# A change to a kernel

A Trainium2 kernel in raw Bass. Each change is traced through the code before it is run; then its result is given, and at the end why.

## The inputs

From the reference program:

~~~python
D_MODEL = 1024
BATCH = 1
SEQ = 512
DEPTH = 1
DEC_BATCH = 8
DEC_SEQ = 8
PAST_LEN = 2048
PAGE_SIZE = 128
N_HEADS = 8
N_KV = 2
HPG = N_HEADS // N_KV
HEAD_DIM = 64
ATTN_WIDTH = N_HEADS * HEAD_DIM
POOL_WIDTH = D_MODEL - ATTN_WIDTH
POOL_WINDOWS = (2, 4, 8, 16)
N_POOL_GROUPS = len(POOL_WINDOWS)
POOL_GROUP = POOL_WIDTH // N_POOL_GROUPS
POOL_HIST = max(POOL_WINDOWS) - 1
BLK = 64
N_SELECT = 16
WINDOW = 512
CMP_HIDDEN = 2 * HEAD_DIM
D_FF = 4 * D_MODEL
Q_BLOCK = 128
KV_WIDTH = N_KV * 2 * HEAD_DIM
PROJ_WIDTH = ATTN_WIDTH + 3 * KV_WIDTH + 3 * N_HEADS + POOL_WIDTH
SPLITS = (ATTN_WIDTH, ATTN_WIDTH + KV_WIDTH, ATTN_WIDTH + 2 * KV_WIDTH,
          ATTN_WIDTH + 3 * KV_WIDTH, ATTN_WIDTH + 3 * KV_WIDTH + 3 * N_HEADS)
BLOCKS_PER_PAGE = PAGE_SIZE // BLK
SCALE = HEAD_DIM ** -0.5
FORCE_SCORE = float(HPG + 1)
NORM_EPS = 1e-6
NEG = -1e30
kernel_name = "hymba_nsa_poolformer_decoder_step"
_drawn_inputs = setup_inputs
def setup_inputs(seed: int = 0) -> dict:
    key = jax.random.key(seed)
    ks = jax.random.split(key, 20)
    n_pages = PAST_LEN // PAGE_SIZE
    n_used = DEC_BATCH * n_pages
    n_pool = n_used + n_used // 4
    wk = min(WINDOW, PAST_LEN)
    nrm = lambda k, shape, scale=1.0: scale * jax.random.normal(k, shape, jnp.float32)
    page_table = jax.random.permutation(ks[0], n_pool)[:n_used].reshape(DEC_BATCH, n_pages).astype(jnp.int32)
    return {
        "x_prompt": nrm(ks[1], (BATCH, SEQ, D_MODEL)),
        "x_sample": nrm(ks[2], (DEC_BATCH, DEC_SEQ, D_MODEL)),
        "cache_cmp": nrm(ks[3], (DEPTH, n_pool, PAGE_SIZE, N_KV, 2, HEAD_DIM)),
        "cache_slc": nrm(ks[4], (DEPTH, n_pool, PAGE_SIZE, N_KV, 2, HEAD_DIM)),
        "state_win": nrm(ks[5], (DEPTH, DEC_BATCH, wk, N_KV, 2, HEAD_DIM)),
        "state_pool": nrm(ks[6], (DEPTH, DEC_BATCH, POOL_HIST, POOL_WIDTH)),
        "page_table": page_table,
        "g_attn": 1.0 + nrm(ks[7], (DEPTH, D_MODEL), 0.05),
        "w_in": nrm(ks[8], (DEPTH, D_MODEL, PROJ_WIDTH), D_MODEL ** -0.5),
        "cmp_pe": nrm(ks[9], (DEPTH, BLK, 2, HEAD_DIM), 0.1),
        "cmp_w1": nrm(ks[10], (DEPTH, 2, BLK, HEAD_DIM, CMP_HIDDEN), (BLK * HEAD_DIM) ** -0.5),
        "cmp_w2": nrm(ks[11], (DEPTH, 2, CMP_HIDDEN, HEAD_DIM), (2.0 / CMP_HIDDEN) ** 0.5),
        "w_pool": nrm(ks[12], (DEPTH, N_POOL_GROUPS, POOL_GROUP, POOL_GROUP), POOL_GROUP ** -0.5),
        "pool_scale": 1.0 + nrm(ks[13], (DEPTH, POOL_WIDTH), 0.1),
        "w_out": nrm(ks[14], (DEPTH, D_MODEL, D_MODEL), D_MODEL ** -0.5),
        "g_mlp": 1.0 + nrm(ks[15], (DEPTH, D_MODEL), 0.05),
        "w_up": nrm(ks[16], (DEPTH, D_MODEL, D_FF), D_MODEL ** -0.5),
        "w_down": nrm(ks[17], (DEPTH, D_FF, D_MODEL), D_FF ** -0.5),
        "g_final": 1.0 + nrm(ks[18], (D_MODEL,), 0.05),
    }
def setup_inputs(seed=0):
    import zlib
    import numpy as np
    out = dict(_drawn_inputs(seed))
    spreads = {}
    factors = {}
    for name, (base, spread) in spreads.items():
        noise = np.random.default_rng([zlib.crc32(name.encode()), seed]).standard_normal(out[name].shape)
        drawn = base * np.exp(spread * noise) if base else spread * noise
        out[name] = __import__('jax').numpy.asarray(drawn.astype(out[name].dtype))
    for name, factor in factors.items():
        out[name] = (out[name] * factor).astype(out[name].dtype)
    return out
~~~

## The kernel

This version passes the check below. Parts that the changes do not touch are left out, as marked.

~~~python
from contextlib import ExitStack
import concourse.bass as bass
from concourse import mybir
import numpy as np
ALU = mybir.AluOpType
ACT = mybir.ActivationFunctionType
AX = mybir.AxisListType
F32 = mybir.dt.float32
F32R = mybir.dt.float32r
BF16 = mybir.dt.bfloat16
I32 = mybir.dt.int32
U32 = mybir.dt.uint32
P = 128
D = 1024
KT_D = D // P
SEQ = 512
# ... lines 17 to 19 left out
TOK = SEQ + NS
HALF = TOK // 2
PTILES = SEQ // P
# ... lines 23 to 26 left out
HD = 64
NKV = 2
HPG = 4
NH = NKV * HPG
KV = NKV * 2 * HD
BLK = 64
NBLK = PAST // BLK
PBLK = SEQ // BLK
# ... lines 35 to 42 left out
UEXT = HIST + SEQ
# ... lines 44 to 46 left out
SCALE = HD ** -0.5
EPS = 1e-6
NEG = -1e30
FORCE = 5.0
Q0, KV0, GL0, U0, PROJ = 0, 512, 1280, 1304, 1816
ROWW = GL0 + 24 - KV0
CHUNK_L = 8
CHUNKS = BLK // CHUNK_L
RING = 4
CHUNKF = CHUNK_L * KV
QUAD = 4
SLOTF = 5 * QUAD * KV
# ... lines 59 to 70 stand in the diff
    t["cmpm"] = (dist >= 0).astype(float).reshape(P, -1)
    t["slopes"] = np.broadcast_to(2.0 ** -(np.arange(NH) + 1.0), (P, NH))
    t["corr"] = np.stack([np.broadcast_to(w / np.minimum(w, np.arange(16) + 1.0), (P, 16)) for w in POOLW],
                         1).reshape(P, -1)
    t["spread8"] = (p[:, None] == np.arange(64)[None] % 8).astype(float)
    t["hmask"] = (p[:, None] // 8 == np.arange(NH)[None]).astype(float)
    t["page4"] = (p[:, None] // 32 == np.arange(4)[None]).astype(float)
    t["page64"] = (p[:, None] // 2 == np.arange(64)[None]).astype(float)
    t["stack17"] = (p[:, None] % 32 == np.arange(17)[None]).astype(float)
    t["quad"] = (p % 32)[:, None].astype(float)
    t["chunk"] = ((p % 2) * CHUNKS)[:, None] + np.arange(CHUNKS)[None] * 1.0
    seq, g, h, tt = p // 64, (p // 32) % 2, (p // 8) % 4, p % 8
    head = g * HPG + h
    slope = 2.0 ** -(head + 1.0)
    end = 64 * (np.arange(NBLK) + 1) - 1
    t["s_cmp"] = -slope[:, None] * (PAST + tt[:, None] - end[None])
    same = (seq[:, None] == seq[None]) & (g[:, None] == g[None]) & (tt[:, None] == tt[None])
    t["headsum"] = same.astype(float)
    t["headrow"] = (head[:, None] == np.arange(NH)[None]).astype(float)
    tok = np.arange(NS)
    pair = np.arange(NB_SEQ // 2)
    d = tt[:, None, None] - (tok % 8)[None, None]
    ok = ((2 * pair[None, :, None] + seq[:, None, None]) == (tok // 8)[None, None]) & (d >= 0)
    t["s_new"] = np.where(ok, -slope[:, None, None] * d, NEG).reshape(P, -1)
    sel = np.zeros((P, len(pair), P))
    for a in pair:
        sel[(2 * a + seq) * 8 + tt, a, p] = 1.0
    t["tokrow"] = sel.reshape(P, -1)
    small = {k: np.ascontiguousarray(v, dtype=np.float32) for k, v in t.items()}
    big = {}
    pos = (np.arange(4)[:, None, None] * 512 + 4 * p[None, None, :] + np.arange(4)[None, :, None]).reshape(-1)
    big["s_slc"] = -slope[:, None] * (PAST + tt[:, None] - pos[None])
    r = (4 * p[None, :] + np.arange(4)[:, None]).reshape(-1)
    dw = WINDOW + tt[:, None] - r[None]
    big["s_win"] = np.where((dw >= 0) & (dw < WINDOW), -slope[:, None] * dw, NEG)
    i = np.arange(NBLK)
    big["before"] = np.broadcast_to((i[None, :] < i[:, None]).astype(float).reshape(1, -1), (P, NBLK * NBLK))
    big = {k: np.ascontiguousarray(v, dtype=np.float32) for k, v in big.items()}
    return small, big
def columns(t):
    at, out = 0, {}
# ... lines 112 to 117 left out
def view(v, *shape):
    if len(shape) == 1:
        return v
    names = "abcd"[:len(shape)]
    return v.rearrange(f"p ({' '.join(names)}) -> p {' '.join(names)}", **dict(zip(names, shape)))
LOW = KT_D * (ROWW + HPG * P)
# ... lines 124 to 129 left out
    at, out = start, {}
# ... lines 131 to 134 left out
def addresses():
    small, _ = tables()
    cw = columns(small)[1]
    core, low = stack(0, (("consts", cw), ("hT", KT_D * TOK), ("mixT", KT_D * TOK), ("small", 160), ("cols", 20),
                          ("zeros", 320), ("ones", P)))
    attention, zone = stack(low + LOW, (("rowsT", TILES * ROWW), ("qT", HPG * TOK), ("kT", 2 * TOK),
                                        ("kcT", NB_SEQ * NBLK + PBLK), ("vcw", (NB_SEQ + 1) * P), ("w2", 2 * HD),
                                        ("peT", BLK), ("gates", TILES * 24), ("grow", 12), ("tab", NB_SEQ * PAGES),
# ... lines 143 to 145 left out
    def sb(name, at, shape, dt=F32):
        return nc.alloc_sbuf_tensor_at(name, shape, dt, offset=SBUF0 + 4 * at)
    return sb
def place(nc, ctx, m):
    sb, a = placer(nc), addresses()
    small, _ = tables()
    m.ccols, cw = columns(small)
    m.consts = sb("consts", a["consts"], [P, cw])
    m.hT = sb("hT", a["hT"], [P, KT_D, TOK])
    m.mixT = sb("mixT", a["mixT"], [P, KT_D, TOK])
    m.small = sb("small", a["small"], [P, 160])
    m.cols = sb("cols", a["cols"], [P, 20])
    m.zeros = sb("zeros", a["zeros"], [1, 640], BF16)
    m.ones = sb("ones", a["ones"], [P, P])
    m.low = sb("low", a["low"], [P, LOW])
# ... lines 161 to 167 stand in the diff
    m.x = sb("px", zone, [P, TILES, D])
    m.xh = sb("pxh", zone + 5120, [P, KT_D, TOK], F32R)
    m.xl = sb("pxl", a["mixT"], [P, KT_D, TOK], F32R)
    m.rows_h = [sb("rows_ah", low, [P, KT_D, RA], F32R), sb("rows_bh", low + 6144, [P, KT_D, RB], F32R)]
    m.rows_l = [sb("rows_al", low + 3072, [P, KT_D, RA], F32R), sb("rows_bl", zone + 9728, [P, KT_D, RB], F32R)]
    m.rows_raw = [sb("rows_araw", zone + 12992, [P, KT_D, RA]), sb("rows_braw", zone + 16064, [P, KT_D, RB])]
# ... lines 174 to 185 left out
    m.rb = sb("prb", a["kT"], [P, TOK])
    m.tf = sb("tab_f", a["kT"] + TOK, [P, P])
    m.t2 = sb("tab_g", a["kT"] + TOK + P, [P, P])
    m.colrows = sb("colrows", a["kT"] + TOK + 2 * P, [20, P])
    m.diag = sb("diag", a["qT"], [P, TILES, P])
def place_attention(nc, m):
    sb, a = placer(nc), addresses()
# ... lines 193 to 195 left out
    m.qT = sb("qT", a["qT"], [P, HPG, TOK])
    m.kT = sb("kT", a["kT"], [P, 2, TOK])
# ... lines 198 to 201 left out
    m.w2 = sb("w2", a["w2"], [P, 2, HD])
    m.peT = sb("peT", a["peT"], [P, BLK])
    m.gates = sb("gates", a["gates"], [P, TILES, 24])
# ... lines 205 to 209 left out
    def at(a, *shape):
        n = int(np.prod(shape))
        return view(m.low[:, a:a + n] if a < LOW else m.zone[:, a - LOW:a - LOW + n], *shape)
# ... lines 213 to 221 left out
    m.w1h = [sb(f"w1h{s}", z + WORK - LOW + 2048 * s, [P, CHUNK_L, HID], F32R) for s in range(2)]
    m.w1l = [sb(f"w1l{s}", z + WORK - LOW + 2048 * s + 1024, [P, CHUNK_L, HID], F32R) for s in range(2)]
    m.pe_in = at(WORK + 10240, P)
    m.hx = at(LOW + 1088, 2, 2, NB_SEQ * NBLK + PBLK)
    m.ht = at(LOW, 2, 2, NB_SEQ * NBLK + PBLK)
    m.slot = [at(SLOTF * s + (s // 2) * (LOW - 2 * SLOTF), 5, QUAD, KV) for s in range(4)]
# ... lines 228 to 234 stand in the diff
    m.spT = [at(w + 1536 + 512 * s, 512) for s in range(3)]
    m.spX = at(w + 3072, 384)
    m.big = at(w + 3456, bw)
    m.qs = at(w + 7040, NB_SEQ * HD)
    m.imp, m.selb = at(w + 7552, 32), at(w + 7584, 32)
    m.o_sb = at(w + 7616, P)
    m.sp = [at(w + 7744, 2720), m.rowsT[:, 0:4, :].rearrange("p a b -> p (a b)")[:, 0:2720]]
    m.skT = [m.kT[:, s, 0:SEQ] for s in range(2)] + m.spT[0:2]
    m.gt, m.eq = (m.qT[:, 2 * s:2 * s + 2, 0:SEQ].rearrange("p c (a b) -> p c a b", b=NBLK) for s in range(2))
def place_mlp(nc, m):
    sb, a = placer(nc), addresses()
    at, _ = stack(a["low"] + LOW, (("xh", KT_D * TOK), ("xl", KT_D * TOK), ("wh", 4 * KT_D * P), ("wl", 4 * KT_D * P),
                                   ("ah", KT_D * TOK), ("al", KT_D * TOK), ("tmp", 4 * TOK), ("norm", 2 * TOK)))
# ... lines 248 to 256 left out
def const(m, name):
    a, n = m.ccols[name]
    return m.consts[:, a:a + n]
def bigconst(m, name):
    a, n = m.bcols[name]
    return m.big[:, a:a + n]
def keys(m, i, br, n=P):
# ... lines 264 to 271 stand in the diff
    eng.indirect_dma_start(m.slot[2 * (n % 2) + e][:, x, :, :].rearrange("p q c -> p (q c)"), None, cache,
                           bass.IndirectOffsetOnAxis(ap=m.idx_slc[:, at:at + 1], axis=0))\
       .then_inc(sems.slc_in[n % 2][x], 16)
def load_window(eng, m, s, b, sems):
    eng.dma_start(m.slot[s][:, 4, :, :].rearrange("p q c -> p (q c)"),
                  m.state_win[0, b].rearrange("(p q) g c d -> p (q g c d)", q=QUAD)).then_inc(sems.win_in[s // 2], 16)
def project(nc, m, sems, sem):
    pb = m.pb
    ident = const(m, "ident")
# ... lines 281 to 301 left out
    ss, rstd = m.small[:, 0:TILES], m.small[:, 8:8 + TILES]
    var = m.small[:, 16:16 + TILES]
    ga, psc = m.cols[:, 0:8], m.cols[:, 16:20]
    pgc = m.small[:, 56:58]
    pgs = m.small[:, 64:96]
    first = lambda i: 0 if i < PTILES else NS
    NU = 8
    def raw_unit(u):
        if u < 4:
            return m.u_raw[:, :, PG * u:PG * u + PG]
        return m.q_raw.rearrange("p k (g j d) -> p k j g d", g=NKV, j=HPG)[:, :, u - 4]
    def slot_unit(slots, u):
        v = slots[u % 4][:, :, :]
        return v if u < 4 else v.rearrange("p k (g d) -> p k g d", g=NKV)
    def half(v, hf):
        return v[:, HALF * hf:HALF * hf + HALF]
    def on_sync(sp):
        sp.dma_start(m.consts[:, 0:P], m.c_small[:, 0:P]).then_inc(ident_in, 16)
# ... lines 320 to 326 left out
        for c, (a, b) in enumerate(((KV0, KV0 + RA), (KV0 + RA, U0))):
# ... lines 328 to 330 left out
            if c == 0:
                sp.dma_start(m.consts[:, P:], m.c_small[:, P:]).then_inc(sems.const_in, 16)
        sp.dma_start(m.tab[:, :], m.page_table.rearrange("(o b) n -> o (b n)", o=1).broadcast_to([P, P]))\
# ... lines 334 to 355 left out
        cgd = lambda v: v.rearrange("p (c g d) -> p g c d", c=2, g=NKV)
        for i in range(PTILES):
            for br, po in ((1, m.o_pslc), (2, m.o_pwin)):
                for g in range(NKV):
                    sp.dma_start(po[0, 0, P * i:P * i + P, g], cgd(m.rowsT[:, i, KV * br:KV * br + KV])[:, g])\
                      .then_inc(states_out, 16)
        for g in range(NKV):
# ... lines 363 to 373 left out
    def on_gpsimd(pool):
        pool.memset(m.zeros[:, :], 0.0).then_inc(sems.cleared, 1)
        pool.memset(m.ones[:, :], 1.0).then_inc(sems.cleared, 1)
# ... lines 377 to 382 left out
    def on_scalar(act):
# ... lines 384 to 402 left out
        def keep_rows(i):
# ... lines 404 to 407 left out
            act.activation(m.rowsT[0:n, i, KV:2 * KV].rearrange("p (c g d) -> p g c d", c=2, g=NKV)[:, 0],
# ... lines 409 to 445 left out
        act.activation(m.gates[:, 0:PTILES, :], m.rowsT[:, 0:PTILES, 3 * KV:ROWW], ACT.Exp, scale=-1.0)\
           .then_inc(gate_step, 1)
        act.activation(m.gates[0:NS, PTILES, :], m.rowsT[0:NS, PTILES, 3 * KV:ROWW], ACT.Exp, scale=-1.0)\
# ... lines 449 to 460 left out
    def on_vector(dve):
# ... lines 462 to 475 left out
        def keep_rows(i):
# ... lines 477 to 479 left out
            gcd = lambda br: m.rowsT[0:n, i, KV * br:KV * br + KV].rearrange("p (c g d) -> p g c d", c=2, g=NKV)
            dve.tensor_scalar(gcd(1)[:, 1], src[lo:P, 0:P].rearrange("p (c d) -> p c d", c=2), f, None, ALU.mult)
            dve.tensor_scalar(gcd(2), src[lo:P, P:P + KV].rearrange("p (g c d) -> p g c d", g=NKV, c=2), f, None,
# ... lines 483 to 485 left out
        def keep_u(u):
# ... lines 487 to 489 left out
            dve.tensor_tensor(m.uT[:, u, HIST + HALF:UEXT], b[:, 0:SEQ - HALF], m.rb[:, HALF:SEQ], ALU.mult)
            dve.tensor_tensor(m.uT[:, u, UEXT:UW].rearrange("p (b r) -> p b r", b=NB_SEQ)[:, :, HIST:USAM],
                              b[:, SEQ - HALF:HALF].rearrange("p (b t) -> p b t", b=NB_SEQ),
                              m.rb[:, SEQ:TOK].rearrange("p (b t) -> p b t", b=NB_SEQ), ALU.mult)\
               .then_inc(tile_kept, 1)
        def keep_q(u):
            dve.wait_ge(unit_mm, u + 1)
            for hf in range(2):
                last = dve.scalar_tensor_tensor(out=half(m.qT[:, u - 4, :], hf),
# ... lines 499 to 501 left out
        def mix(gi, steps):
# ... lines 503 to 506 left out
            while s < w:
                if steps:
                    dve.wait_ge(pool_step, steps)
                dve.tensor_tensor(dst[:, 2 * s - 1:UW], src[:, 2 * s - 1:UW], src[:, s - 1:UW - s], ALU.add)\
# ... lines 511 to 515 left out
            dve.tensor_tensor(src[:, HIST:HIST + 16], src[:, HIST:HIST + 16],
                              const(m, "corr")[:, 16 * gi:16 * gi + 16], ALU.mult).then_inc(pool_step, 1)
# ... lines 518 to 520 left out
            dve.scalar_tensor_tensor(out=m.dT[:, gi, 0:SEQ], in0=src[:, HIST:UEXT], scalar=1.0 / w,
                                     in1=m.uT[:, gi, HIST:UEXT], op0=ALU.mult, op1=ALU.subtract)\
               .then_inc(pool_step, 1)
            dve.scalar_tensor_tensor(out=m.dT[:, gi, SEQ:TOK].rearrange("p (b t) -> p b t", b=NB_SEQ),
# ... lines 525 to 549 left out
        dve.tensor_scalar(var, ss, 1.0 / D, EPS, ALU.mult, ALU.add).then_inc(norm_step, 1)
        dve.wait_ge(norm_step, STD)
        dve.reciprocal(rstd, rstd).then_inc(norm_step, 1)
# ... lines 553 to 564 left out
        dve.tensor_tensor(t2.rearrange("p (a k) -> p a k", k=4), tf.rearrange("p (a k) -> p a k", k=4),
                          const(m, "page4").unsqueeze(1).broadcast_to([P, 32, 4]), ALU.mult).then_inc(idx_step, 1)
        dve.wait_ge(idx_step, 2)
        dve.tensor_reduce(pgs, t2.rearrange("p (a k) -> p a k", k=4), AX.X, ALU.add).then_inc(idx_step, 1)
        dve.wait_ge(idx_step, 3)
        dve.tensor_scalar(m.idx_slc[:, :], pgs, 32.0, const(m, "quad"), ALU.mult, ALU.add).then_inc(idx_step, 1)
        dve.tensor_tensor(t2.rearrange("p (a k) -> p a k", k=64), tf.rearrange("p (a k) -> p a k", k=64),
                          const(m, "page64").unsqueeze(1).broadcast_to([P, 2, 64]), ALU.mult).then_inc(idx_step, 1)
        dve.wait_ge(idx_step, 5)
        dve.tensor_reduce(pgc, t2.rearrange("p (a k) -> p a k", k=64), AX.X, ALU.add).then_inc(idx_step, 1)
        dve.wait_ge(idx_step, 6)
        dve.scalar_tensor_tensor(out=m.idx_cmp[:, :, :], in0=pgc.unsqueeze(2).broadcast_to([P, 2, CHUNKS]),
                                 scalar=2.0 * CHUNKS,
                                 in1=const(m, "chunk").unsqueeze(1).broadcast_to([P, 2, CHUNKS]),
                                 op0=ALU.mult, op1=ALU.add).then_inc(idx_step, 1)
        dve.wait_ge(rb_step, RB_SUMMED)
        dve.tensor_copy(m.rb[:, 0:SEQ], pb[0][:, :])
        dve.tensor_copy(m.rb[:, SEQ:TOK], pb[1][:, 0:NS]).then_inc(rb_step, 1)
# ... lines 583 to 612 left out
        dve.tensor_scalar(m.gates[:, 0:PTILES, :], m.gates[:, 0:PTILES, :], 1.0, None, ALU.add).then_inc(gate_step, 1)
# ... lines 614 to 617 left out
        dve.reciprocal(m.gates[0:NS, PTILES, :], m.gates[0:NS, PTILES, :]).then_inc(gate_step, 1)
# ... lines 619 to 712 left out
def load_chunk(eng, m, sems, ck):
    cache = m.cache_cmp.rearrange("l n (h k q) g c d -> (l n h k) (q g c d)", h=2, k=CHUNKS)
    for hf in range(2):
        eng.indirect_dma_start(m.raw[ck % 2][:, hf, :], None, cache,
                               bass.IndirectOffsetOnAxis(ap=m.idx_cmp[:, hf, ck:ck + 1], axis=0))\
           .then_inc(sems.raw_in[ck % 2], 16)
def load_w1(eng, m, sems, ck):
    for c in range(2):
        eng.dma_start(m.w1[ck % 2][HD * c:HD * c + HD, :, :],
                      m.cmp_w1[0, c, CHUNK_L * ck:CHUNK_L * ck + CHUNK_L].rearrange("l d h -> d l h"))\
           .then_inc(sems.w1_in[ck % 2], 16)
def compress(nc, m, sems, sem):
    pb = m.pb
    ident = const(m, "ident")
# ... lines 727 to 759 left out
    def on_scalar(act):
# ... lines 761 to 770 left out
        for br in range(2):
            act.wait_ge(kt_turned, br + 1)
            act.activation(m.kT[:, br, 0:SEQ], pb[5 + br][:, :], ACT.Copy, scale=-1.0).then_inc(kt_kept, 1)
        act.wait_ge(kt_turned, 3)
        act.activation(m.kT[:, :, SEQ:TOK], pb[7][:, 0:2 * NS].rearrange("p (b t) -> p b t", b=2), ACT.Copy)\
# ... lines 776 to 812 left out
    def on_vector(dve):
# ... lines 814 to 832 left out
        for c in range(2):
# ... lines 834 to 836 left out
            dve.scalar_tensor_tensor(out=m.ht[:, c], in0=m.ht[:, c], scalar=1 / GELU_K, in1=m.hx[:, c],
                                     op0=ALU.add, op1=ALU.mult).then_inc(gelu, 1)
        for c in range(2):
            dve.wait_ge(gtanh, c + 1)
            dve.scalar_tensor_tensor(out=m.hx[:, c], in0=m.ht[:, c], scalar=1.0, in1=m.hx[:, c], op0=ALU.add,
# ... lines 842 to 851 left out
    def on_tensor(pe):
# ... lines 853 to 870 left out
        for c in range(2):
            pe.matmul(pb[2 + c][:, 0:P], m.zeros[0:1, 0:P], m.zeros[0:1, P:2 * P], start=True, stop=True)
        def turn(u):
# ... lines 874 to 883 left out
            for q in range(2):
                for hg in range(4):
                    at = KV * (2 * (u % CU) + q) + P * (hg % 2)
                    for r in range(2):
                        half = slice(64 * r, 64 * r + 64)
# ... lines 889 to 892 left out
        def hidden(u):
            ck = u // CU
            half = [slice(HD * c, HD * c + HD) for c in range(2)]
# ... lines 896 to 909 left out
        def hidden_prompt(ck):
            for a in range(CHUNK_L):
                l, j = CHUNK_L * ck + a, a % 4
                for c in range(2):
                    half = slice(HD * c, HD * c + HD)
                    last = pe.matmul(pb[2 + c][32 * j:32 * j + 17, 0:P], m.blkp[half, l, :],
                                     m.w1[ck % 2][half, a, :], start=False, stop=False, skip_group_check=True,
                                     tile_position=(HD * c, 32 * j))
# ... lines 918 to 920 left out
        for u in range(UNITS + 1):
# ... lines 922 to 927 left out
            if u == UNITS - 1:
                pe.wait_ge(phid, PSUM_KEPT)
                for c in range(2):
                    last = pe.matmul(pb[3][:, 256 + 17 * c:273 + 17 * c], m.p16[c], const(m, "stack17"),
# ... lines 932 to 935 left out
        for g in range(2):
            last = pe.matmul(pb[0][HD * g:HD * g + HD, 0:NBT + PBLK], m.w2[:, 0, :], m.hx[:, 0, g, :],
# ... lines 938 to 940 left out
        for b in range(NB_SEQ + 1):
            n = NBLK if b < NB_SEQ else PBLK
            for g in range(2):
                last = pe.matmul(pb[1 + b // 4][0:n, P * (b % 4) + HD * g:P * (b % 4) + HD * g + HD],
                                 m.hx[:, 1, g, NBLK * b:NBLK * b + n], m.w2[:, 1, :], start=True, stop=True)
            if b in (3, 7, 8):
                last.then_inc(kc_mm, 1)
    return on_sync, on_gpsimd, on_scalar, on_vector, on_tensor
# ... lines 949 to 955 stand in the diff
    kc_ready, c_scored, c_step, c_exp, c_ready, c_turned, ct_ready = (
        sem("kc_ready"), sem("c_scored"), sem("c_step"), sem("c_exp"), sem("c_ready"),
        sem("c_turned"), sem("ct_ready"))
    U = 2 * PTILES
    AHEAD = 4
    tile = lambda v: PTILES - 1 - (v % U) // 2
    width = lambda v: P * (tile(v) + 1)
    branch = lambda v: v % 2
    nm = lambda v: m.small[:, 2 * (v % 4):2 * (v % 4) + 2]
    su = lambda v: m.small[:, 8 + 2 * (v % 4):8 + 2 * (v % 4) + 2]
    cst, csum = m.small[:, 32:64], m.small[:, 64:96]
    heads = [P, PTILES, NH, PBLK]
    cc4 = m.cc.rearrange("p (i h n) -> p i h n", i=PTILES, h=NH)
    KC0 = NB_SEQ * NBLK
    def per_head(v):
        return v.rearrange("p (i h) -> p i h", h=NH)
    with nc.Block() as block:
        @block.sync
        def _(sp):
            for b in range(4):
                load_window(sp, m, b, b, sems)
        @block.gpsimd
        def _(pool):
            pool.memset(m.kc2, 0.0).then_inc(sems.cleared, 1)
# ... lines 980 to 988 stand in the diff
        @block.scalar
# ... lines 990 to 997 stand in the diff
                act.wait_ge(p_turned, j * U + (v + 1))
                act.activation(m.cpT[v % 2][:, 1, 0:width(v)], pb[5][:, 0:width(v)], ACT.Copy).then_inc(kept_act, 1)
            def body(j, last):
                for u in range(U):
                    if not last or u + 1 < U:
                        keep_turned(j, u + 1)
                    if u == U - 1:
                        act.wait_ge(o_done, j + 1)
                        act.activation(m.mixT[:, j, 0:SEQ], pb[6][:, :],
                                       ACT.Copy).then_inc(o_kept, 1)
                    if not last or u + AHEAD < U:
                        exponent(j, u + AHEAD)
            exponent(0, 0)
            act.wait_ge(c_step, 3)
            act.activation(m.cc, m.cc, ACT.Exp).then_inc(c_exp, 1)
            act.wait_ge(c_scored, 2)
            act.activation(m.vrep[0:64, :], pb[6][0:64, 0:P], ACT.Copy).then_inc(ct_ready, 1)
            exponent(0, 1)
            for v in range(2, AHEAD):
                exponent(0, v)
            keep_turned(0, 0)
            for j in range(HPG):
# ... lines 1020 to 1051 stand in the diff
            def body(j, last):
                for u in range(U):
                    if not last or u + 1 < U:
                        keep_turned(j, u + 1)
                    if not last or u + AHEAD < U:
# ... lines 1057 to 1064 stand in the diff
                last = dve.tensor_copy(m.kc2[a:a + HD, PBLK * g:PBLK * g + PBLK], m.kcT[a:a + HD, KC0:KC0 + PBLK])
            last.then_inc(kc_ready, 1)
# ... lines 1067 to 1073 stand in the diff
            for g in range(2):
                c = cc4[:, :, HPG * g:HPG * g + HPG, :]
                last = dve.tensor_tensor(c, c, pb[7][:, 0:256].rearrange("p (i j g n) -> p g i j n", i=PTILES, j=HPG,
                                                                         g=2)[:, g], ALU.add)
            last.then_inc(c_step, 1)
            dve.wait_ge(c_step, 1)
            dve.tensor_reduce(per_head(cst), cc4, AX.X, ALU.max).then_inc(c_step, 1)
            dve.wait_ge(c_step, 2)
            dve.tensor_tensor(cc4, cc4, per_head(cst).unsqueeze(3).broadcast_to(heads), ALU.subtract)\
# ... lines 1083 to 1085 left out
            dve.tensor_tensor(cc4, cc4, const(m, "cmpm").rearrange("p (i n) -> p i n", n=PBLK).unsqueeze(2)
                              .broadcast_to(heads), ALU.mult).then_inc(c_step, 1)
            dve.wait_ge(c_step, 4)
            dve.tensor_reduce(per_head(csum), cc4, AX.X, ALU.add).then_inc(c_step, 1)
# ... lines 1090 to 1093 left out
            dve.reciprocal(csum, csum).then_inc(c_step, 1)
            sums(0, 2)
            dve.wait_ge(c_step, 7)
            dve.tensor_tensor(per_head(csum), per_head(csum), m.gates[:, 0:PTILES, 0:NH], ALU.mult)\
# ... lines 1098 to 1100 left out
            dve.tensor_tensor(cc4, cc4, per_head(csum).unsqueeze(3).broadcast_to(heads), ALU.mult)\
# ... lines 1102 to 1108 left out
            heads_first = [64, HPG, NKV, HD]
            dve.tensor_tensor(m.vst[0:64].rearrange("p j (g d) -> p j g d", g=NKV),
                              m.vrep[0:64, :].rearrange("p (g d) -> p g d", g=NKV).unsqueeze(1).broadcast_to(heads_first),
                              const(m, "hmask")[0:64, :].rearrange("p (g j) -> p j g", g=NKV).unsqueeze(3)
                              .broadcast_to(heads_first), ALU.mult).then_inc(vst_staged, 1)
            for j in range(HPG):
                body(j, j == HPG - 1)
        @block.tensor
# ... lines 1117 to 1128 stand in the diff
                if v >= 1:
                    pe.wait_ge(kept_dve, j * U + v)
                    pe.wait_ge(kept_act, j * U + v)
                n = tile(v) + 1
                for g in range(2):
                    for k in range(n):
                        to = 64 * (n * g + k)
                        for h in range(2):
                            half = slice(64 * h, 64 * h + 64)
                            last = pe.transpose(pb[4 + h][:, to:to + 64], m.cp[v % 4][half, g, P * k:P * k + P],
                                                ident[half, half])
                last.then_inc(p_turned, 1)
            def values(j, u):
                i, br = tile(u), branch(u)
                pe.wait_ge(kept_dve, j * U + (u + 1))
                pe.wait_ge(kept_act, j * U + (u + 1))
                if u == 0:
                    if j:
                        pe.wait_ge(o_kept, j)
                out = lambda g: pb[6][HD * g:HD * g + HD, P * i:P * i + P]
                for k in range(i + 1):
                    for g in range(2):
                        last = pe.matmul(out(g), values_at(m, k, br)[:, HD * g:HD * g + HD],
                                         m.cpT[u % 2][:, :, 64 * ((i + 1) * g + k):64 * ((i + 1) * g + k) + 64],
                                         start=(br == 0 and k == 0), stop=False,
                                         skip_group_check=True)
                if br == 1:
                    for g in range(2):
                        last = pe.matmul(out(g), m.vst[0:64, j, HD * g:HD * g + HD], m.ccT[0:64, P * i:P * i + P],
                                         start=False, stop=True, skip_group_check=True)
                if u == U - 1:
# ... lines 1160 to 1168 stand in the diff
            scores(0, 1)
            pe.wait_ge(kc_ready, 1)
            for i in range(PTILES):
                for j in range(HPG):
                    a = 64 * i + 16 * j
                    last = pe.matmul(pb[7][:, a:a + 16], m.qT[:, j, P * i:P * i + P], m.kc2, start=True, stop=True)
            last.then_inc(c_scored, 1)
            pe.matmul(pb[6][0:64, 0:P], const(m, "spread8")[0:PBLK, :], m.vc[0:PBLK, NB_SEQ, :], start=True, stop=True)\
              .then_inc(c_scored, 1)
            for v in range(2, AHEAD):
# ... lines 1179 to 1184 left out
            pe.wait_ge(vst_staged, 1)
            for j in range(HPG):
                body(j, j == HPG - 1)
def sample(nc, m, sems, sem):
    pb = m.pb
    ident = const(m, "ident")
# ... lines 1191 to 1196 left out
    c_step, c_exp, p_cmp, imp_mm, sel_step, selb_ready, pre_ready = (
        sem("sc_step"), sem("sc_exp"), sem("p_cmp"), sem("imp_mm"), sem("sel_step"), sem("selb_ready"),
        sem("s_pre_ready"))
    rank, win_summed, summed, mx_ready, exped = sem("rank"), sem("win_summed"), sem("s_summed"), sem("mx_ready"), sem("s_exped")
    p_turned, pt_act, pt_dve, v_done = sem("s_p_turned"), sem("pt_act"), sem("pt_dve"), sem("v_done")
    f_step, o_step, merged, o_turned, o_kept = (
        sem("f_step"), sem("o_step"), sem("merged"), sem("so_turned"), sem("so_kept"))
    sm = m.small
# ... lines 1205 to 1211 left out
    ORDER = (0, 4, 1, 2, 3)
    X = len(ORDER)
    UN = 2 * X
    VN = X + 1
# ... lines 1216 to 1218 left out
    def pack(eng, n, u):
        x, e = ORDER[u // 2], u % 2
        if e == 0 or PACKER[u - 1] != PACKER[u]:
            if x < 4:
                eng.wait_ge(sems.slc_in[n % 2][x], 32 * (n // 2 + 1))
            else:
                eng.wait_ge(sems.win_in[n % 2], 32 * (n // 2 + 1))
        if UN * n + u >= 3:
            eng.wait_ge(k_turned, UN * n + u - 2)
        dst = m.kst[(UN * n + u) % 3].rearrange("p (a d) -> p a d", d=HD)
        src = m.slot[2 * (n % 2) + e][:, x].rearrange("p q (g k) -> p (q g) k", g=NKV)[:, :, 0:HD]
        if PACKER[u] == "act":
            eng.activation(dst, src, ACT.Copy).then_inc(packed["act"], 1)
        else:
            eng.tensor_copy(dst, src).then_inc(packed[PACKER[u]], 1)
    def count_packed(n, u):
        return n * PACKER.count(PACKER[u]) + PACKER[:u + 1].count(PACKER[u])
    with nc.Block() as block:
        @block.sync
        def _(sp):
# ... lines 1239 to 1243 left out
            sp.wait_ge(v_done, VN * (NPAIR - 2) + X)
# ... lines 1245 to 1247 left out
        def _(pool):
            pool.memset(m.qs, 0.0).then_inc(sems.cleared, 1)
            for n in range(NPAIR):
# ... lines 1251 to 1255 left out
                if n >= 2:
                    pool.wait_ge(p_turned, VN * (n - 1))
                for x in range(4):
                    pool.tensor_tensor(
                        m.sp[n % 2][:, 512 * x:512 * x + 512].rearrange("p (m b q) -> p m b q", m=4, b=8),
                        bigconst(m, "s_slc")[:, 512 * x:512 * x + 512].rearrange("p (m b q) -> p m b q", m=4, b=8),
                        m.selb[:, 8 * x:8 * x + 8].unsqueeze(1).unsqueeze(3).broadcast_to([P, 4, 8, 16]),
                        ALU.add).then_inc(pre_ready, 1)
# ... lines 1264 to 1270 left out
        def _(act):
# ... lines 1272 to 1276 left out
            def keep_output(n):
                act.wait_ge(o_turned, n + 1)
                for g in range(2):
                    a = HD * g
                    last = act.activation(
                        m.mixT[a:a + HD, 0:HPG, SEQ + 2 * DEC * n:SEQ + 2 * DEC * (n + 1)]
                        .rearrange("p h (e t) -> p e h t", e=2),
                        pb[5][a:a + HD, OT:OT + P].rearrange("p (e g h t) -> p e g h t", e=2, g=2, h=HPG)[:, :, g],
                        ACT.Copy)
                last.then_inc(o_kept, 1)
            def exponents(n):
                act.wait_ge(mx_ready, n + 1)
                act.activation(m.sp[n % 2][:, 0:NSL], m.sp[n % 2][:, 0:NSL], ACT.Exp, bias=nmx(n)[:, 0:1],
                               accum_out=ssum(n)[:, 0:1])
                act.activation(m.sp[n % 2][:, WIN0:CMP0], m.sp[n % 2][:, WIN0:CMP0], ACT.Exp, bias=nmx(n)[:, 1:2],
                               accum_out=ssum(n)[:, 1:2]).then_inc(exped, 1)
            for n in range(NPAIR + 1):
                if n < NPAIR:
                    for u in range(3 if n != 1 else 0):
                        pack(act, n, u)
                    for u in range(UN):
                        if u == 1:
                            act.wait_ge(c_step, n * C_STEPS + 2)
                            act.activation(m.sp[n % 2][:, CMP0:CMP0 + NBLK], m.sp[n % 2][:, CMP0:CMP0 + NBLK], ACT.Exp,
# ... lines 1301 to 1307 left out
                if n >= 1:
                    for i in range(3):
                        act.wait_ge(p_turned, VN * (n - 1) + i + 1)
# ... lines 1311 to 1323 left out
        def _(dve):
            dve.wait_ge(sems.cleared, 4)
            for g in range(NKV):
                a = HD * g
                last = dve.tensor_copy(
                    m.qs[a:a + HD, :].rearrange("p (b g h t) -> p b g h t", b=NB_SEQ, g=NKV, h=HPG)[:, :, g],
                    m.qT[a:a + HD, :, SEQ:TOK].rearrange("p h (b t) -> p b h t", b=NB_SEQ))
# ... lines 1331 to 1333 left out
            dve.tensor_tensor(gt12, gt12, const(m, "headrow").unsqueeze(1).broadcast_to([P, 12, NH]), ALU.mult)\
               .then_inc(g_step, 1)
            dve.wait_ge(g_step, 1)
            dve.tensor_reduce(m.grow[:, :], gt12, AX.X, ALU.add).then_inc(g_step, 1)
            dve.wait_ge(g_step, 2)
            def small_scores(n):
                cmpp, s_new = m.sp[n % 2][:, CMP0:CMP0 + NBLK], const(m, "s_new")[:, NS * n:NS * n + NS]
                dve.wait_ge(n_scored, n + 1)
                dve.tensor_tensor_reduce(cmpp, const(m, "s_cmp"), pb[5][:, 128:160], 1.0, -3e38, ALU.add, ALU.max,
# ... lines 1343 to 1345 left out
                dve.tensor_tensor_reduce(m.sp[n % 2][:, PAST:NSL], s_new, pb[5][:, 0:NS], 1.0, -3e38, ALU.add,
                                         ALU.max, mx(n)[:, 4:5])
                dve.tensor_tensor_reduce(m.sp[n % 2][:, WIN0 + WINDOW:CMP0], s_new, pb[5][:, NS:2 * NS], 1.0, -3e38,
                                         ALU.add, ALU.max, mx(n)[:, 6:7])
            def compressed(n):
                cmpp = m.sp[n % 2][:, CMP0:CMP0 + NBLK]
                dve.wait_ge(c_exp, n + 1)
                dve.reciprocal(csum, csum).then_inc(c_step, 1)
                dve.wait_ge(c_step, n * C_STEPS + 3)
                dve.tensor_scalar(cmpp, cmpp, csum, None, ALU.mult).then_inc(p_cmp, 1)
            def select(n):
# ... lines 1357 to 1362 left out
                ib = m.imp.unsqueeze(1).unsqueeze(1).broadcast_to(shape)
                ia = m.imp.rearrange("p (c a) -> p c a", c=2).unsqueeze(3).broadcast_to(shape)
                if n:
                    dve.wait_ge(rank, n)
                dve.tensor_tensor(m.gt, ib, ia, ALU.is_gt)
# ... lines 1368 to 1371 left out
                dve.tensor_tensor(m.eq, m.eq, bigconst(m, "before").rearrange("p (c a b) -> p c a b", c=2, b=NBLK),
                                  ALU.mult).then_inc(sel_step, 1)
                dve.wait_ge(sel_step, n * SEL_STEPS + 4)
                dve.tensor_tensor(m.gt, m.gt, m.eq, ALU.add).then_inc(sel_step, 1)
                dve.wait_ge(sel_step, n * SEL_STEPS + 5)
                if n:
                    dve.wait_ge(pre_ready, 4 * n)
                dve.tensor_reduce(m.selb.rearrange("p (c a) -> p c a", c=2), m.gt, AX.X, ALU.add)\
                   .then_inc(rank, 1)
                dve.wait_ge(rank, n + 1)
                dve.tensor_scalar(m.selb, m.selb, N_SELECT - 1.5, NEG, ALU.is_ge, ALU.mult).then_inc(selb_ready, 1)
            def merge(n):
                dve.wait_ge(exped, n + 1)
                dve.reciprocal(ssum(n), ssum(n)).then_inc(f_step, 1)
# ... lines 1386 to 1392 left out
                for k, f in enumerate((ssum(n)[:, 1:2], m.grow[:, 3 * n:3 * n + 1])):
                    dve.wait_ge(o_step, n * O_STEPS + k + 1)
                    dve.scalar_tensor_tensor(out=m.o_sb, in0=pb[4][:, P * (k + 1):P * (k + 2)], scalar=f,
                                             in1=m.o_sb, op0=ALU.mult, op1=ALU.add)\
                       .then_inc(o_step if k == 0 else merged, 1)
            for n in range(NPAIR + 1):
                if n < NPAIR:
# ... lines 1400 to 1404 left out
                    dve.wait_ge(scored, X * n + 2)
                    dve.tensor_tensor_reduce(m.sp[n % 2][:, WIN0:WIN0 + WINDOW], bigconst(m, "s_win"), pb[4][:, :],
                                             1.0, -3e38, ALU.add, ALU.max, mx(n)[:, 5:6]).then_inc(win_summed, 1)
                    for x in range(4):
                        dve.wait_ge(pre_ready, n * 4 + x + 1)
                        dve.wait_ge(scored, X * n + ORDER.index(x) + 1)
                        a = 512 * x
                        dve.tensor_tensor_reduce(m.sp[n % 2][:, a:a + 512], m.sp[n % 2][:, a:a + 512], pb[x][:, :],
                                                 1.0, -3e38, ALU.add, ALU.max, mx(n)[:, x:x + 1]).then_inc(summed, 1)
                    dve.wait_ge(win_summed, n + 1)
                    dve.wait_ge(summed, 4 * n + 4)
                    dve.tensor_reduce(nmx(n)[:, 0:1], mx(n)[:, 0:5], AX.X, ALU.max, negate=True)
                    dve.tensor_reduce(nmx(n)[:, 1:2], mx(n)[:, 5:7], AX.X, ALU.max, negate=True).then_inc(mx_ready, 1)
                if n >= 1:
                    for i in range(3, VN):
                        dve.wait_ge(p_turned, VN * (n - 1) + i + 1)
                        dve.wait_ge(v_done, VN * (n - 1) + i - 2)
                        if i < X:
# ... lines 1423 to 1429 left out
        def _(pe):
            for n in range(NPAIR):
                last = pe.matmul(pb[0][:, 24 * n:24 * n + 24], const(m, "tokrow")[0:NS, P * n:P * n + P],
                                 m.gates[0:NS, PTILES, :], start=True, stop=True)
            last.then_inc(g_mm, 1)
            pe.wait_ge(qs_ready, 1)
            def queries(n, e):
                return m.qs[:, HD * (2 * n + e):HD * (2 * n + e + 1)]
# ... lines 1438 to 1480 left out
            def turn_probs(n, i):
                if i == 0:
                    pe.wait_ge(exped, n + 1)
# ... lines 1484 to 1497 left out
                last.then_inc(p_turned, 1)
            def values(n, i):
                if i < 3:
                    pe.wait_ge(pt_act, 3 * n + i + 1)
                else:
                    pe.wait_ge(pt_dve, 3 * n + i - 2)
                if i == 0:
                    pe.wait_ge(win_summed, min(n + 2, NPAIR))
                    if n:
                        pe.wait_ge(merged, n)
                out = lambda e, r: pb[4][64 * e:64 * e + 64, P * r:P * r + P]
                for mm in range(QUAD if i < X else 0):
                    for e in range(2):
                        last = pe.matmul(out(e, int(ORDER[i] == 4)).rearrange("p (g d) -> p g d", g=NKV),
                                         m.spT[i % 3][:, P * mm + 64 * e:P * mm + 64 * e + 64],
                                         m.slot[2 * (n % 2) + e][:, ORDER[i], mm, :]
                                         .rearrange("p (g k) -> p g k", g=NKV)[:, :, HD:2 * HD],
                                         start=(i == 0 and mm == 0), stop=False, skip_group_check=True)
                if i == X:
                    for e in range(2):
                        pe.matmul(out(e, 2), m.spX[0:NBLK, 2 * P + 64 * e:2 * P + 64 * e + 64], m.vc[:, 2 * n + e, :],
                                  start=False, stop=False, skip_group_check=True)
                        for br in range(2):
                            last = pe.matmul(out(e, br), m.spX[0:NS, P * br + 64 * e:P * br + 64 * e + 64],
                                             values_at(m, PTILES, br, NS), start=False, stop=(br == 1),
                                             skip_group_check=True)
                last.then_inc(v_done, 1)
# ... lines 1525 to 1549 left out
def load_w_out(eng, m, sems, s):
    dst = m.raw_w[s]
    src = m.w_out[0][:, 512 * s:512 * s + 512]
    for g in range(2):
        eng.dma_start(dst[HD * g:HD * g + HD, 0:HPG, :],
                      src[256 * g:256 * g + 256, :].rearrange("(j d) n -> d j n", d=HD)).then_inc(sems.ring_in[s], 16)
    eng.dma_start(dst[:, HPG:KT_D, :], src[512:D, :].rearrange("(k p) n -> p k n", p=P)).then_inc(sems.ring_in[s], 16)
def mlp(nc, m, sems, sem):
    pb = m.pb
# ... lines 1559 to 1581 left out
    with nc.Block() as block:
        @block.sync
        def _(sp):
            sp.dma_start(m.gfin, m.g_final.rearrange("(o d) -> o d", o=1).broadcast_to([P, D])).then_inc(gf_in, 16)
# ... lines 1586 to 1604 left out
        def _(pool):
            for n in range(1, KT_D - 1):
# ... lines 1607 to 1609 left out
                pool.tensor_tensor(sqsum, sqsum, m.sq[n % 2], ALU.add).then_inc(sq_added, 1)
            for n in range(1, KT_D - 1):
# ... lines 1612 to 1614 left out
                pool.tensor_tensor(sqsum, sqsum, m.sq[n % 2], ALU.add).then_inc(sq_added, 1)
# ... lines 1616 to 1672 left out
        def _(dve):
# ... lines 1674 to 1699 left out
            dve.reciprocal(m.rb, m.rb).then_inc(rb_ready, 1)
# ... lines 1701 to 1735 left out
            dve.tensor_scalar(yv, pb[0][:, 0:TILES], 1.0 / D, EPS, ALU.mult, ALU.add).then_inc(y_norm, 1)
            dve.wait_ge(y_norm, Y_STD)
            dve.reciprocal(yv, yv).then_inc(y_norm, 1)
# ... lines 1739 to 1822 left out
def build(nc, m):
    with ExitStack() as ctx:
        place(nc, ctx, m)
        def sem(name):
            return ctx.enter_context(nc.semaphore(name))
# ... lines 1828 to 1883 left out
~~~

## The check

Each version is built for the chip and then run in the instruction-level simulator with its race detector on. The run must end, and the outputs must be finite and agree with the reference within bounds. A version can fail by a data race, a semaphore race, a deadlock, NaN or inf, wrong values, a read of memory that it has not written, or a refusal by the build. The simulator fills memory that was never written with NaN and refuses most reads of bytes that still belong to an earlier tile. The race detector takes semaphore waits and drains, with what follows from them, as order. Queue order serves between TensorE's matmuls and transposes, except in the row-tile case below; on another engine it does not order a compute instruction's write after an earlier compute instruction's read, whatever the distance. It also counts as data races, when nothing orders them, two engines on one PSUM bank and 32-partition quadrant, reads included; two matmuls from different row tiles of one tiling mode into one bank and quadrant; and two Pool instructions in which different Q7 cores both read or both write the same 16 partitions, the cores being counted from each operand's start partition. A wait on an engine's compute instruction covers its earlier compute instructions. Most reads of SBUF or PSUM bytes last written under another tensor's name are refused, padding included.

## Change 1, to the kernel above

~~~diff
--- before.py
+++ after.py
@@ -59,12 +59,22 @@
 GELU_C, GELU_K = 0.7978845608028654, 0.044715
 def rows(i):
     return P if i < PTILES else NS
+def halves(v):
+    bits = (np.ascontiguousarray(v, dtype=np.float32).view(np.uint32) >> 16).astype(np.uint16)
+    return bits.view(np.float32)
 def tables():
     t = {}
     p = np.arange(P)
     t["ident"] = np.eye(P)
-    x = np.arange(SEQ)[None, :] - (SEQ - P)
-    t["negd"] = np.where(x <= p[:, None], x - p[:, None], NEG)
+    x = np.arange(SEQ) - (SEQ - P)
+    left, right = np.zeros((P, HPG, P)), np.zeros((P, SEQ))
+    for g in range(NKV):
+        slope = 2.0 ** -(HPG * g + np.arange(HPG) + 1.0)
+        left[64 * g] = slope[:, None] * p[None]
+        left[64 * g + 1:64 * g + 3] = -slope[None, :, None]
+        right[64 * g:64 * g + 3] = np.ones(SEQ), x % P, x - x % P
+    future = np.where(p[None] > p[:, None], -NEG, 0.0)
+    t["pen"] = halves(np.concatenate([left.reshape(P, -1), right, future, np.eye(P)], axis=1))
     q = np.arange(SEQ).reshape(PTILES, P).T[:, :, None]
     dist = q - (64 * (np.arange(PBLK)[None, None, :] + 1) - 1)
     t["cmpd"] = np.where(dist >= 0, -dist, NEG).reshape(P, -1)
@@ -161,7 +171,11 @@
     m.raw_w = [view(m.low[:, 4096 * s:4096 * s + 4096], KT_D, 512) for s in range(2)]
     m.gfin = m.low[:, 8192:8192 + D]
     m.sq = [m.low[:, 9216 + TOK * s:9216 + TOK * (s + 1)] for s in range(2)]
-    m.pb = [ctx.enter_context(nc.psum_tensor(f"bank{i}", [P, 512], F32)) for i in range(8)]
+    m.banks = ctx.enter_context(nc.psum_tensor("banks", [P, 8, 512], F32))
+    m.pb = [m.banks[:, i, :] for i in range(8)]
+    pen = sb("penalties", a["consts"] + m.ccols["pen"][0], [P, 2 * m.ccols["pen"][1]], BF16)
+    m.pen_q = view(pen[:, 0:HPG * P], HPG, P)
+    m.pen_k, m.future, m.ident16 = pen[:, 512:1024], pen[:, 1024:1152], pen[:, 1152:1280]
 def place_project(nc, m):
     sb, a = placer(nc), addresses()
     low, zone = a["low"], a["zone"]
@@ -228,7 +242,6 @@
     w = WORK
     m.cp = [at(w + 1024 * s, 2, 512) for s in range(4)]
     m.cpT = [at(w + 4096 + 1024 * s, 2, 512) for s in range(2)]
-    m.pre = at(w + 6144, 2, 512)
     m.vst, m.ccT, m.cc = at(w + 7168, HPG, P), at(w + 7680, 512), at(w + 8192, 256)
     m.vrep, m.kc2 = at(w + 8448, P), at(w + 8704, 16)
     m.kst = [at(w + 512 * s, 512) for s in range(3)]
@@ -264,8 +277,6 @@
     return m.rowsT[0:n, i, KV * (br + 1):KV * (br + 1) + P]
 def values_at(m, i, br, n=P):
     return m.rowsT[0:n, i, KV * (br + 1) + P:KV * (br + 2)]
-def hold(eng, m, k):
-    eng.memset(m.small[:, 150 + k:151 + k], 0.0)
 def load_pages(eng, m, n, e, x, sems):
     cache = m.cache_slc.rearrange("l n (r q) g c d -> (l n r) (q g c d)", q=QUAD)
     at = (2 * n + e) * 4 + x
@@ -949,7 +960,7 @@
 def prompt(nc, m, sems, sem):
     pb = m.pb
     ident = const(m, "ident")
-    pre_ready, vst_staged, rec = sem("pre_ready"), sem("vst_staged"), sem("rec")
+    vst_staged = sem("vst_staged")
     scored, smax, exped, scl_ready = sem("scored"), sem("smax"), sem("exped"), sem("scl_ready")
     scaled, p_turned, kept_act, kept_dve = sem("scaled"), sem("p_turned"), sem("kept_act"), sem("kept_dve")
     o_done, o_kept = sem("o_done"), sem("o_kept")
@@ -980,9 +991,12 @@
             loads = [(n, e, x) for n in range(2) for x in range(4) for e in range(2)]
             for t in range(HPG * U):
                 pool.wait_ge(scl_ready, t + 1)
-                v = t % U
-                pool.tensor_tensor(m.cp[v % 4][:, :, 0:width(v)], m.cp[v % 4][:, :, 0:width(v)],
-                                   su(v).unsqueeze(2).broadcast_to([P, 2, width(v)]), ALU.mult).then_inc(scaled, 1)
+                j, v = t // U, t % U
+                for g in range(2):
+                    a = NH * (1 + branch(v)) + HPG * g + j
+                    last = pool.tensor_scalar(m.cp[v % 4][:, g, 0:width(v)], m.cp[v % 4][:, g, 0:width(v)],
+                                              su(v)[:, g:g + 1], m.gates[:, tile(v), a:a + 1], ALU.mult, ALU.mult)
+                last.then_inc(scaled, 1)
                 if 1 <= t <= len(loads):
                     n, e, x = loads[t - 1]
                     load_pages(pool, m, n, e, x, sems)
@@ -990,8 +1004,10 @@
         def _(act):
             def exponent(j, v):
                 act.wait_ge(smax, j * U + (v + 1))
+                if j * U + v >= 4:
+                    act.wait_ge(p_turned, j * U + (v - 3))
                 for g in range(2):
-                    last = act.activation(m.cp[v % 4][:, g, 0:width(v)], m.cp[v % 4][:, g, 0:width(v)], ACT.Exp,
+                    last = act.activation(m.cp[v % 4][:, g, 0:width(v)], pb[2 * (v % 2) + g][:, 0:width(v)], ACT.Exp,
                                           bias=nm(v)[:, g:g + 1], scale=-1.0, accum_out=su(v)[:, g:g + 1])
                 last.then_inc(exped, 1)
             def keep_turned(j, v):
@@ -1020,32 +1036,13 @@
                 body(j, j == HPG - 1)
         @block.vector
         def _(dve):
-            def stage_penalties(j):
-                for g in range(2):
-                    last = dve.tensor_scalar(m.pre[:, g, :], const(m, "negd"),
-                                             const(m, "slopes")[:, j + HPG * g:j + HPG * g + 1], -1.0, ALU.mult,
-                                             ALU.mult)
-                last.then_inc(pre_ready, 1)
             def sums(j, v):
-                w = width(v)
-                if v % U == 0:
-                    dve.wait_ge(pre_ready, j + (v // U + 1))
                 dve.wait_ge(scored, j * U + (v + 1))
-                if v >= 4:
-                    dve.wait_ge(p_turned, j * U + (v - 3))
-                hold(dve, m, v % U)
-                for g in range(2):
-                    last = dve.tensor_tensor_reduce(m.cp[v % 4][:, g, 0:w], m.pre[:, g, SEQ - w:SEQ],
-                                                    pb[2 * (v % 2) + g][:, 0:w], 1.0, 3e38, ALU.add, ALU.min,
-                                                    nm(v)[:, g:g + 1])
-                last.then_inc(smax, 1)
+                dve.tensor_reduce(nm(v), m.banks[:, 2 * (v % 2):2 * (v % 2) + 2, 0:width(v)], AX.X, ALU.min)\
+                   .then_inc(smax, 1)
             def factors(j, v):
                 dve.wait_ge(exped, j * U + (v + 1))
-                a = NH * (1 + branch(v))
-                gt = m.gates[:, tile(v), a:a + NH].rearrange("p (g h) -> p g h", g=2)[:, :, j + v // U]
-                dve.reciprocal(su(v), su(v)).then_inc(rec, 1)
-                dve.wait_ge(rec, j * U + (v + 1))
-                dve.tensor_tensor(su(v), su(v), gt, ALU.mult).then_inc(scl_ready, 1)
+                dve.reciprocal(su(v), su(v)).then_inc(scl_ready, 1)
             def keep_turned(j, v):
                 dve.wait_ge(p_turned, j * U + (v + 1))
                 dve.tensor_copy(m.cpT[v % 2][:, 0, 0:width(v)], pb[4][:, 0:width(v)]).then_inc(kept_dve, 1)
@@ -1057,8 +1054,6 @@
                         sums(j, u + AHEAD)
                     if not last or u + AHEAD - 1 < U:
                         factors(j, u + AHEAD - 1)
-                    if not last and u == AHEAD - 1:
-                        stage_penalties(j + 1)
             dve.wait_ge(sems.cleared, 3)
             for g in range(2):
                 a = HD * g
@@ -1067,7 +1062,6 @@
             dve.tensor_tensor(cc4, const(m, "cmpd").rearrange("p (i n) -> p i n", n=PBLK).unsqueeze(2)
                               .broadcast_to(heads), const(m, "slopes").unsqueeze(1).unsqueeze(3).broadcast_to(heads),
                               ALU.mult).then_inc(c_ready, 1)
-            stage_penalties(0)
             sums(0, 0)
             dve.wait_ge(c_ready, 1)
             dve.wait_ge(c_scored, 1)
@@ -1117,12 +1111,19 @@
         def _(pe):
             def scores(j, v):
                 i, w = tile(v), width(v)
-                if v >= 2:
-                    pe.wait_ge(smax, j * U + (v - 1))
+                bank = lambda g: pb[2 * (v % 2) + g]
+                side = [slice(HD * g, HD * g + HD) for g in range(2)]
+                if j * U + v >= 2:
+                    pe.wait_ge(exped, j * U + (v - 1))
                 for g in range(2):
-                    a = HD * g
-                    last = pe.matmul(pb[2 * (v % 2) + g][:, 0:w], m.qT[a:a + HD, j + v // U, P * i:P * i + P],
-                                     m.kT[a:a + HD, branch(v), 0:w], start=True, stop=True)
+                    pe.matmul(bank(g)[:, 0:w], m.pen_q[side[g], (j + v // U), :], m.pen_k[side[g], SEQ - w:SEQ],
+                              start=True, stop=False)
+                for g, r in ((0, 0), (1, 1), (0, 1), (1, 0)):
+                    pe.matmul(bank(g)[:, w - P:w], m.ident16[side[r], :], m.future[side[r], :], start=False,
+                              stop=False)
+                for g in range(2):
+                    last = pe.matmul(bank(g)[:, 0:w], m.qT[side[g], (j + v // U), P * i:P * i + P],
+                                     m.kT[side[g], branch(v), 0:w], start=False, stop=True)
                 last.then_inc(scored, 1)
             def turn(j, v):
                 pe.wait_ge(scaled, j * U + (v + 1))
@@ -1160,9 +1161,9 @@
                     last.then_inc(o_done, 1)
             def body(j, last):
                 for u in range(U):
-                    values(j, u)
                     if not last or u + 1 < U:
                         turn(j, u + 1)
+                    values(j, u)
                     if not last or u + AHEAD < U:
                         scores(j, u + AHEAD)
             scores(0, 0)
~~~

### Trace

1. The hunks in order.
 - `halves` and `tables`: `t["negd"]` (512 float32 columns) becomes `t["pen"]`, bf16 pairs packed into float32.
 - `place`: one PSUM tensor `banks` [P, 8, 512] replaces eight; `m.pb[i]` become slices. A new SBUF tensor `penalties` (BF16) lies on the `pen` columns of `consts`.
 - Layout: `m.pre` goes. `hold` goes.
 - Semaphores `pre_ready` and `rec` go in `prompt`.
 - Pool: `tensor_scalar` with two pointer scalars, `su` and `gates`, writes `m.cp`.
 - ACT: `exponent` reads PSUM banks 0 to 3 and takes over the `p_turned` wait.
 - DVE: `stage_penalties` goes; `sums` is one reduce over two banks; `factors` is one reciprocal.
 - PE: `scores` makes two penalty matmuls, four identity matmuls and two QK matmuls; its wait moves from `smax` to `exped`. `turn(j, u + 1)` now precedes `values(j, u)`.

2. Shape and value of the table. Columns are 4*128 + 512 + 128 + 128 = 1280 bf16, so `halves` gives 640 float32 columns. `2 * m.ccols["pen"][1]` is 1280. The slices 0:512, 512:1024, 1024:1152 and 1152:1280 match the concatenation.
 The penalty is `left.T @ right` = slope*p - slope*(x % P) - slope*(x - x % P) = slope*(p - x). The old code had (x - p) * slope * -1, the same. Factors are powers of two times integers up to 127, and multiples of 128, all exact in bf16.
 `future` holds 1e30 (to bf16) where column > row, and `ident16` times it over both row halves reproduces it on the diagonal block. Zero times 1e30 is 0. The values close.

3. Space: `consts` grows by 640 - 512 = 128 columns, 512 bytes per partition. The `stack` limits are left out, so no total can be formed.

4. Who writes `penalties`? The only printed loads of those columns are `sp.dma_start(m.consts[:, 0:P], ...)` and `sp.dma_start(m.consts[:, P:], m.c_small[:, P:])`. "ident" is the first table and takes columns 0:128, so `pen` is filled by the second DMA, under the name `consts`.
 The readers use another tensor: `pen = sb("penalties", a["consts"] + m.ccols["pen"][0], ..., BF16)`, a separate `alloc_sbuf_tensor_at`. No changed line writes `m.pen_q`, `m.pen_k`, `m.future` or `m.ident16`, and these names are introduced by this diff, so no unchanged line can write through them.
 Could it count as a mere view? A view would be made from `m.consts`, as `const` does with `m.consts[:, a:a + n]`. Here a second named tensor is allocated over the same bytes. The check refuses most reads of bytes "last written under another tensor's name".
 First such read: `scores(0, 0)`, the first PE call in `prompt`. It passes the `j * U + v >= 2` test with 0, waits for nothing, and its first matmul takes `m.pen_q[side[0], 0, :]` and `m.pen_k[side[0], 0:512]`. Those bytes were last written as `consts`. The read is refused.

5. Are the accumulating matmuls ordered? With K = 64, `side[0]` is rows 0-63 and `side[1]` rows 64-127, with M = 128 in each. The sequence into bank 0 is: penalty rows 0-63, identity (0, 0) rows 0-63, identity (0, 1) rows 64-127, QK rows 0-63. Bank 1 receives rows 64-127, 64-127, 0-63, 64-127.
 All four quadrants of the bank are written by both row tiles, with no wait between. The Trainium skill's PSUM page says different row tiles cannot access one PSUM bank at the same time and that software must synchronise them. The check does not let TensorE queue order serve across row tiles of one tiling mode in one bank and quadrant. The old code kept row tile g in bank g alone. The loop order `((0, 0), (1, 1), (0, 1), (1, 0))` only spaces them out. This is a second fault, a data race, later in the same `scores(0, 0)`: it needs the identity matmul (0, 1), the fifth.

6. Accumulation flags: `start=True` covers columns 0:w of each bank, the partial matmuls cover w-P:w with `start=False`, and QK has `stop=True`. For w = 512 or 128 every column added to was set by the penalty matmul, so the arithmetic is right. These calls omit `skip_group_check`, which other partial accumulations set; the group check is not printed, so this decides nothing.

7. Does the new `exped` wait protect bank reuse? `scores(0, 2)` waits `exped` >= 1, so `exponent(0, 0)` has read banks 0 and 1; that itself followed `smax` 1, the DVE reduce. `scores(1, 0)`, called as v = 8, j = 0, waits 7, so position 6, which used the same banks, has been read. It closes on `pe.wait_ge(exped, j * U + (v - 1))`.
 DVE and ACT on one bank: `exponent` waits `smax` for that v, and the reduce waits `scored`.

8. `m.cp` reuse: `exponent(0, 4)` overwrites `cp[0]` after `p_turned` >= 1, which follows `scaled` 1, so the Pool write and PE transposes are over. `su(4)` overwrites `su(0)` under the same wait. `nm(4)` is written by a reduce after `scored` 5, whose matmuls waited `exped` >= 3, covering the bias read at v = 0. This closes.

9. Removed code: `pre_ready` and `rec` lose both their increments and their waits in the printed prompt lines; `sample` has its own `s_pre_ready`. The reciprocal's output goes to Pool through `scl_ready`. Pool's two pointer scalars share float32, and all operands are SBUF. Each `g` instruction uses all partitions from 0, so cores keep their own 16. This closes.

10. Does the PE swap deadlock? At u = 0, `turn(0, 1)` waits `scaled` 2 and `kept_*` 1; `keep_turned(0, 0)` ran in the prologue, so neither needs `values(0, 0)`. At u = 3, `turn(0, 4)` waits `scaled` 5, produced from `exponent(0, 4)`, issued by ACT at u = 0. `scores(0, 7)` waits `exped` 6, from `exponent(0, 5)`, issued at ACT u = 1 with `p_turned` 2 already passed. At the last trip, j = 3 and u = 7, `turn` is skipped and `values` ends the queue. `cpT[0]` is rewritten for v = 2 after `p_turned` 3, and that turn follows `values(0, 0)` on PE. No cycle appears.

11. Weighing. The faults are the read through `penalties` of bytes written as `consts`, and the cross-row-tile race in one bank. Both are certain on every schedule. The read comes first: it is an operand of the first new matmul, four instructions before the first matmul from the other row tile into an already written bank. The forecast is a refused read of another tensor's bytes, with the PSUM race as the next failure.

Verdict before the run: it reads memory that it has not written, or goes out of bounds (chance of passing: 3 in 100).

### Result

The version read memory that it had not written, or went out of bounds.

~~~text
RuntimeError: Attempt to read data for sbuf tensor penalties_57 (id: 14) accessed memory that's potentially conflicting with
  - consts_49 (line 157, 
~~~

## Trying a fix

Step 4 found it: `penalties_57` is the tensor behind `m.pen_q` and `m.pen_k`, and `consts_49`, from line 157, is the name under which the DMA wrote those bytes. The message is cut after "line 157,". Step 5's row-tile race is mended too.

~~~diff
--- before.py
+++ after.py
@@ -60,20 +60,18 @@
 def rows(i):
     return P if i < PTILES else NS
-def halves(v):
-    bits = (np.ascontiguousarray(v, dtype=np.float32).view(np.uint32) >> 16).astype(np.uint16)
-    return bits.view(np.float32)
 def tables():
     t = {}
     p = np.arange(P)
     t["ident"] = np.eye(P)
-    x = np.arange(SEQ) - (SEQ - P)
-    left, right = np.zeros((P, HPG, P)), np.zeros((P, SEQ))
+    left, right, shift = np.zeros((P, P)), np.zeros((P, P)), np.zeros((P, PTILES))
     for g in range(NKV):
-        slope = 2.0 ** -(HPG * g + np.arange(HPG) + 1.0)
-        left[64 * g] = slope[:, None] * p[None]
-        left[64 * g + 1:64 * g + 3] = -slope[None, :, None]
-        right[64 * g:64 * g + 3] = np.ones(SEQ), x % P, x - x % P
+        slope = 2.0 ** -(HPG * g + 1.0)
+        left[64 * g] = slope * p
+        left[64 * g + 1:64 * g + 3] = -slope
+        right[64 * g] = 1.0
+        right[64 * g + 1] = p
+        shift[64 * g + 2] = P * (np.arange(PTILES) - (PTILES - 1.0))
     future = np.where(p[None] > p[:, None], -NEG, 0.0)
-    t["pen"] = halves(np.concatenate([left.reshape(P, -1), right, future, np.eye(P)], axis=1))
+    t["pen"] = np.concatenate([left, right, future, shift], axis=1)
     q = np.arange(SEQ).reshape(PTILES, P).T[:, :, None]
     dist = q - (64 * (np.arange(PBLK)[None, None, :] + 1) - 1)
@@ -174,7 +172,4 @@
     m.banks = ctx.enter_context(nc.psum_tensor("banks", [P, 8, 512], F32))
     m.pb = [m.banks[:, i, :] for i in range(8)]
-    pen = sb("penalties", a["consts"] + m.ccols["pen"][0], [P, 2 * m.ccols["pen"][1]], BF16)
-    m.pen_q = view(pen[:, 0:HPG * P], HPG, P)
-    m.pen_k, m.future, m.ident16 = pen[:, 512:1024], pen[:, 1024:1152], pen[:, 1152:1280]
 def place_project(nc, m):
     sb, a = placer(nc), addresses()
@@ -243,4 +238,7 @@
     m.cp = [at(w + 1024 * s, 2, 512) for s in range(4)]
     m.cpT = [at(w + 4096 + 1024 * s, 2, 512) for s in range(2)]
+    pen = sb("penalties", z + w - LOW + 6144, [P, 1280], BF16)
+    m.pen_q = view(pen[:, 0:HPG * P], HPG, P)
+    m.pen_k, m.future, m.ident16 = pen[:, 512:1024], pen[:, 1024:1152], pen[:, 1152:1280]
     m.vst, m.ccT, m.cc = at(w + 7168, HPG, P), at(w + 7680, 512), at(w + 8192, 256)
     m.vrep, m.kc2 = at(w + 8448, P), at(w + 8704, 16)
@@ -961,5 +959,5 @@
     pb = m.pb
     ident = const(m, "ident")
-    vst_staged = sem("vst_staged")
+    pen_ready, vst_staged = sem("pen_ready"), sem("vst_staged")
     scored, smax, exped, scl_ready = sem("scored"), sem("smax"), sem("exped"), sem("scl_ready")
     scaled, p_turned, kept_act, kept_dve = sem("scaled"), sem("p_turned"), sem("kept_act"), sem("kept_dve")
@@ -1055,4 +1053,12 @@
                     if not last or u + AHEAD - 1 < U:
                         factors(j, u + AHEAD - 1)
+            penc = const(m, "pen")
+            for j in range(HPG):
+                dve.tensor_scalar(m.pen_q[:, j, :], penc[:, 0:P], 2.0 ** -j, None, ALU.mult)
+            for k in range(PTILES):
+                dve.tensor_scalar(m.pen_k[:, P * k:P * k + P], penc[:, P:2 * P], penc[:, 3 * P + k:3 * P + k + 1],
+                                  None, ALU.add)
+            dve.tensor_copy(m.future, penc[:, 2 * P:3 * P])
+            dve.tensor_copy(m.ident16, ident).then_inc(pen_ready, 1)
             dve.wait_ge(sems.cleared, 3)
             for g in range(2):
@@ -1119,7 +1125,6 @@
                     pe.matmul(bank(g)[:, 0:w], m.pen_q[side[g], (j + v // U), :], m.pen_k[side[g], SEQ - w:SEQ],
                               start=True, stop=False)
-                for g, r in ((0, 0), (1, 1), (0, 1), (1, 0)):
-                    pe.matmul(bank(g)[:, w - P:w], m.ident16[side[r], :], m.future[side[r], :], start=False,
-                              stop=False)
+                for g in range(2):
+                    pe.matmul(bank(g)[:, w - P:w], m.ident16, m.future, start=False, stop=False)
                 for g in range(2):
                     last = pe.matmul(bank(g)[:, 0:w], m.qT[side[g], (j + v // U), P * i:P * i + P],
@@ -1167,4 +1172,5 @@
                     if not last or u + AHEAD < U:
                         scores(j, u + AHEAD)
+            pe.wait_ge(pen_ready, 1)
             scores(0, 0)
             scores(0, 1)
~~~

DVE now writes `penalties` under its own name in the space `m.pre` left, and PE waits on `pen_ready`. The table needs 388 float32 columns instead of 640. One 128-row identity matmul per bank leaves only row tile g beside it, a mix `values` already makes in bank 6. Left open: that the left-out `z` is the zone's base is likely, and a group check of the partial columns could object. Chance of passing: 70 in 100.

The patched version passed the check.

The patched version passed in the simulator and was not run on a chip. It cures both faults: `penalties` is written under its own name, and each bank keeps row tile g beside a full-height matmul. The two were not tested apart. It gives up the packed table and `halves`, and PE now waits for ten DVE instructions before `scores(0, 0)`. The placement through the left-out `z` was a guess at left-out lines.

## Why change 1 failed

The deciding rule is the check's own: most reads of bytes last written under another tensor's name are refused. Before the change, DVE read `negd` through `m.consts`, the name it was loaded under. On a chip the aliased address would hold the loaded bf16 pairs, so this fault is the checker's objection only, and for it the patch satisfies the check without mending anything that a chip would meet.

The row-tile hazard is real and separate; before the change row tile g stayed in bank g.

The trace in hindsight. Step 4 decided it. The message confirms the two names, though not the reading instruction. Step 5's second fault was not shown by a run, because the refusal came first; the patched version lacks it.

Step 7 holds: `scores(1, 0)` is reached as v = 8 from u + AHEAD with u = 4, and `exped` reaching 7 means that positions 0 to 6 are done.

Step 6 left the omitted `skip_group_check` open. The patched version still adds partial columns without it and passed.

Step 3 left the space sum open, on left-out lines. The patched version does not settle it, since its table is smaller.

To carry over. When a change gives bytes of an existing SBUF tensor a second name through an allocation at an address, check who writes them under the new name before the first read; a tensor that is written under its own name, with a wait before the first reader, avoids the question, even on bytes that another tensor used before.
